# A change to a kernel

A Trainium2 kernel in raw Bass. Each change is traced through the code before it is run; then its result is given, and at the end why.

## The inputs

From the reference program:

~~~python
D_MODEL = 1024
BATCH = 1
SEQ = 512
DEPTH = 2
HEAD_DIM = 64
D_MIX = D_MODEL
DN_HEADS = 6
DN_WIDTH = DN_HEADS * HEAD_DIM
FX_HEADS = 6
FX_WIDTH = FX_HEADS * HEAD_DIM
POOL_GROUPS = 4
POOL_WIDTH = D_MIX - DN_WIDTH - FX_WIDTH
POOL_GROUP_DIM = POOL_WIDTH // POOL_GROUPS
POOL_WINDOWS = (2, 4, 8, 16)
CONV_WIDTH = 4
DN_CHUNK = 64
FX_BLOCK = 128
D_FF = 2816
N_EXPERTS = 8
TOP_K = 2
D_FF_EXPERT = 1536
N_DENSE = (DEPTH + 1) // 2
N_MOE = DEPTH // 2
EPS = 1e-6
N_IN = 4 * DN_WIDTH + 2 * DN_HEADS + 3 * FX_WIDTH + FX_HEADS + POOL_WIDTH
F32 = jnp.float32
DEPTH_2 = 1
CHUNK = 64
N_MEM = 256
A_HEADS = 8
A_HEAD_DIM = 64
A_WIDTH = A_HEADS * A_HEAD_DIM
DECAY_LORA = 64
AAA_LORA = 64
GATE_LORA = 128
LNX_EPS = 64e-5
B_BLOCKS = 8
B_WIDTH = 512
B_BLOCK_DIM = B_WIDTH // B_BLOCKS
B_CONV = 4
LRU_C = 8.0
X_HEADS = 4
X_HEAD_DIM = D_MODEL // X_HEADS
FFN_CONV = 3
NORM_EPS = 1e-6
RWKV_COLS = 3 * A_WIDTH + DECAY_LORA + AAA_LORA + GATE_LORA
_drawn_inputs = setup_inputs
def setup_inputs(seed=0):
    out = dict(first_inputs(seed))
    for name, value in second_inputs(seed + 1).items():
        if name != "x":
            out[name + "_2"] = value
    return out
def setup_inputs(seed=0):
    import zlib
    import numpy as np
    out = dict(_drawn_inputs(seed))
    spreads = {}
    factors = {'fx_qnorm': 3.849,
     'fx_knorm': 3.444,
     'b_in_2': 2.725,
     'k_k_2': 8.0,
     'k_a_2': 3.254,
     'lnx_g_2': 4.09,
     'lnx_b_2': 8.0,
     'conv_b_b_2': 3.892,
     'b_rg_a_2': 8.0,
     'b_rg_x_2': 8.0,
     'norm_x_g_2': 8.0,
     'norm_mem_g_2': 7.849,
     'ffn_conv_b_2': 33.618,
     'norm_ffn_g_2': 8.0}
    for name, (base, spread) in spreads.items():
        noise = np.random.default_rng([zlib.crc32(name.encode()), seed]).standard_normal(out[name].shape)
        drawn = base * np.exp(spread * noise) if base else spread * noise
        out[name] = __import__('jax').numpy.asarray(drawn.astype(out[name].dtype))
    for name, factor in factors.items():
        out[name] = (out[name] * factor).astype(out[name].dtype)
    return out
~~~

## The kernel

This version passes the check below. Parts that the changes do not touch are left out, as marked.

~~~python
import math
from contextlib import ExitStack
import concourse.bass as bass
from concourse import mybir
F32 = mybir.dt.float32
F32R = mybir.dt.float32r
ALU = mybir.AluOpType
ACT = mybir.ActivationFunctionType
AX = mybir.AxisListType
P = 128
T = 512
D = 1024
DT = D // P
TT = T // P
HD = 64
CH = 64
NCH = T // CH
# ... lines 18 to 20 left out
EARLY, EARLY_AT = DT // 2 * 3 * P, 223_200
# ... lines 22 to 31 left out
def turn_identity(m, pe, out, n):
    for _ in range(n):
        pe.transpose(out, m.ident[:, :], m.ident[:, :])
# ... lines 35 to 38 left out
    def sb(self, name, shape, dt=F32):
        self.tensors += 1
        return self.enter_context(self.nc.sbuf_tensor(f"{self.what}_{self.tensors}_{name}", shape, dt))
    def banks(self):
        return self.m.all_banks
    def sem(self, name):
        s = self.m.free_sems.pop() if self.m.free_sems else self.nc.alloc_semaphore(f"{name}_{self.what}_{len(self.sems)}")
        self.sems.append(s)
        return s
# ... lines 48 to 60 left out
        self.root, self.scaled, self.steps, self.opened = root, scaled, steps, opened
# ... lines 62 to 66 left out
        src = ap.rearrange("(k p) -> k p", p=width)
# ... lines 68 to 95 left out
    m.early = Early(m, EARLY_AT)
    m.ident = persist.sb("ident", [P, P])
    m.ones = persist.sb("ones", [P, P])
# ... lines 99 to 101 left out
    m.eps = persist.sb("eps", [P, 1])
# ... lines 103 to 106 left out
    m.act_lo = persist.sb("act_lo", [P, DT, T], F32R)
# ... lines 108 to 111 left out
        ps = ph.banks()
        zeroed, filled, const, masked = ph.sem("zeroed"), ph.sem("filled"), ph.sem("const"), ph.sem("masked")
        x_landed = [ph.sem(f"x_landed{t}") for t in range(TT)]
        turned, copied_even, copied_odd = ph.sem("turned"), ph.sem("copied_even"), ph.sem("copied_odd")
        block = ph.enter_context(nc.Block())
        places, at = [], 0
        for names, src, n, width, twice in params:
# ... lines 119 to 182 left out
    def __init__(self, m, ph, ps, x, gain, hi, lo, n=T, full=None, rstd=None, keep=None):
        self.m, self.x, self.gain, self.hi, self.lo, self.n = m, x, gain, hi, lo, n
# ... lines 185 to 192 left out
                ph.sem(s) for s in ("squared", "added", "added_high", "added_all", "summed", "root"))
# ... lines 194 to 255 left out
        self.tiles, self.hi, self.lo = tiles, hi, lo
        self.rounded, self.done = ph.sem("y_rounded"), ph.sem("y_done")
# ... lines 258 to 292 left out
        self.z, self.logs, self.hi, self.lo = z, logs, hi, lo
        self.rooted, self.scaled, self.rounded, self.done = (ph.sem(f"z_{n}") for n in ("rooted", "scaled", "rounded", "done"))
# ... lines 295 to 297 left out
        act.activation(self.logs, self.logs, ACT.Exp, scale=-0.5).then_inc(self.rooted, 1)
# ... lines 299 to 312 left out
def norm_of(m, gain, hi=None, lo=None, full=None, rstd=None, keep=None):
# ... lines 314 to 320 left out
class Early:
    def __init__(self, m, at):
        self.tile = m.nc.alloc_sbuf_tensor_at("early", [P, EARLY], F32, offset=at)
        self.landed, self.sent = m.nc.alloc_semaphore("early_landed"), 0
    def load(self, sp, sources):
        kt, width, at = sources[0].shape[1], sum(src.shape[2] for src in sources), 0
        for src in sources:
# ... lines 328 to 333 left out
    def __init__(self, groups, nf, load, hi, lo, dve, act=None, kt=DT, n=T, loads=(1, 1), after=None, tiles_a_group=1):
        self.groups, self.nf, self.load, self.hi, self.lo = groups, nf, load, hi, lo
        self.dve, self.act, self.kt, self.n, self.loads = dve, act, kt, n, loads
        self.after, self.tiles_a_group = after, tiles_a_group
        self.taken, self.base, self.begin, self.needs, self.by_rows = None, None, None, None, False
# ... lines 339 to 347 left out
        tiles = self.half(q)
# ... lines 349 to 374 left out
        w_hi = [ph.sb(f"w_hi{s}", [P, slot_size], F32R) for s in range(2)]
        w_lo = [ph.sb(f"w_lo{s}", [P, slot_size], F32R) for s in range(2)]
        ps = ph.banks()
        landed = [[ph.sem(f"landed{s}{q}") for q in range(2)] for s in range(2)]
        first = first and first(ph, ps[:, 7:8])
        rounded, split, full, taken = (ph.sem(s) for s in ("rounded", "split", "full", "taken"))
# ... lines 381 to 392 left out
        at = [[0, 0], [0, 0]]
# ... lines 394 to 418 left out
        parts = [range(0, half_kt), range(half_kt, jobs[0].kt)]
# ... lines 420 to 450 left out
        def walk(eng, split_group, empty, before, then, at_first, after_second, extra, opened=None):
# ... lines 452 to 686 left out
    def act(eng, g, b, n, src=None, func=ACT.Silu):
# ... lines 688 to 725 left out
    m.before = persist.sb("before", [P, CH])
# ... lines 727 to 736 left out
    for base, step, mult in ((0, 1, -HD), (HD - 1, -1, HD)):
# ... lines 738 to 745 left out
    def step(ins):
        nonlocal n
        n += 1
        ins.then_inc(done, 1)
        pool.wait_ge(done, n)
    def keep(view, base, pattern, mult, op=ALU.is_ge, fill=0.0):
        step(pool.affine_select(out=view, in_=view, compare_op=op, fill=fill, base=base, pattern=pattern,
                                channel_multiplier=mult))
# ... lines 754 to 784 left out
        ps = ph.banks()
# ... lines 786 to 978 left out
        ps = ph.banks()
# ... lines 980 to 1098 left out
def turn_part(m, ph, ps, pairs, n=T, banks=8):
    nt = n // P
    tiles = [(src, dst, tile) for src, dst, k in pairs for tile in range(k)]
    turned, kept = ph.sem("turned"), ph.sem("kept")
    def tensor(pe):
        for k, (src, _, tile) in enumerate(tiles):
# ... lines 1105 to 1117 left out
        turn = turn_part(m, ph, ph.banks(), pairs, n)
# ... lines 1119 to 1125 left out
def plain_job(m, w, first, groups, nf, dst, hi=None, lo=None, **more):
# ... lines 1127 to 1134 left out
    return Job(groups, nf, load, hi if hi is not None else m.act_hi, lo if lo is not None else m.act_lo, dve, n=more.get("n", T))
def add_job(m, w, ps, nf=2):
# ... lines 1137 to 1147 left out
HALF = DT // 2
COLS = 3 * P
# ... lines 1150 to 1154 left out
        w_hi = [ph.sb(f"w_hi{s}", [P, HALF, COLS], F32R) for s in range(2)]
        w_lo = [ph.sb(f"w_lo{s}", [P, HALF, COLS], F32R) for s in range(2)]
        ps = ph.banks()
        landed = [ph.sem(f"landed{s}") for s in range(3)]
        norm = first(ph, ps[:, 7:8])
        norm.weights_before = {1: 0, 4: 1}
        rounded, split, full, taken = (ph.sem(s) for s in ("rounded", "split", "full", "taken"))
        part_rounded, part_split = ph.sem("part_rounded"), ph.sem("part_split")
        parts = [slice(0, P), slice(P, COLS)]
# ... lines 1164 to 1168 left out
        bank = lambda g: 4 * (g % 2)
# ... lines 1170 to 1298 left out
def dn_aside(m, ph, ps, taken, l, mix, s, r, fx):
# ... lines 1300 to 1314 left out
    (tap, conv, silu, squared, summed, logged, rooted, normed) = (
        ph.sem(n) for n in ("tap", "conv", "silu", "squared", "summed", "logged", "rooted", "normed"))
    (fsquared, fsummed, flogged, frooted, fnormed) = (
        ph.sem(n) for n in ("fsquared", "fsummed", "flogged", "frooted", "fnormed"))
    g_act, g_dve, rows_done, spread, made, turned, kept = (
        ph.sem(n) for n in ("g_act", "g_dve", "rows_done", "spread", "made", "turned", "kept"))
# ... lines 1321 to 1323 left out
    consts, landed, pooled, p_full, p_kept = (ph.sem(n) for n in ("consts", "landed", "pooled", "p_full", "p_kept"))
# ... lines 1325 to 1377 left out
    def keep(act, n, dst, p, bank=7):
        act.wait_ge(turned, n)
        act.activation(dst[:, :, p * P:(p + 1) * P], ps[:, bank, :].rearrange("p (t n) -> p t n", t=TT), ACT.Copy).then_inc(kept, 1)
    def head_log(act, w, t):
        act.wait_ge(fsummed, 3 * w + t + 1)
        act.activation((fsq_q, fsq_k)[w][:, t, :], ps[:, 3, :], ACT.Ln, scale=(1.0, 1.0 / HD)[w],
                       bias=(eps_q, m.eps)[w][:, 0:1]).then_inc(flogged, 1)
# ... lines 1385 to 1390 left out
    def scalar(act, h):
# ... lines 1392 to 1425 left out
        if h == 8:
            for t in range(6):
                act.wait_ge(summed, t + 1)
                act.activation((sq_q, sq_k)[t // 3][:, t % 3, :], ps[:, 3 + 4 * (t % 2), :], ACT.Ln,
                               bias=m.eps[:, 0:1]).then_inc(logged, 1)
# ... lines 1431 to 1499 left out
    steps = [0]
    def step(dve, ins):
        steps[0] += 1
        ins.then_inc(pooled, 1)
        dve.wait_ge(pooled, steps[0])
    def means(dve, j):
        src, into, other = xp[:, j], spare[:, 0], spare[:, 1]
        for k in range(2 * j + 2):
# ... lines 1508 to 1511 left out
            src, into, other = into, other, into
# ... lines 1513 to 1594 left out
    def turn(pe, src, p, bank=7):
        for t in range(TT):
            last = pe.transpose(ps[:, bank, t * P:(t + 1) * P], src[:, p, t * P:(t + 1) * P], m.ident[:, :])
        last.then_inc(turned, 1)
# ... lines 1599 to 1665 left out
def forget_attention_part(m, ph, ps, r, fx, masked):
    H, PIECES = 6, 6 * TT
    q, k, v, v_tok, o_t, q_even, k_even = fx.q, fx.k, fx.v, fx.v_tok, fx.o, fx.q_even, fx.k_even
    prob, prob_t = (m.nc.alloc_sbuf_tensor_at(m.name(n), [P, DT, T], F32, offset=at) for n, at in (("prob", m.hi_at), ("prob_t", m.lo_at)))
    top, total = ph.sb("top", [P, 2, TT]), ph.sb("total", [P, 2, TT])
    v_turned, v_kept, even_copied, even_own, odd_own, odd_keys = (
        ph.sem(s) for s in ("v_turned", "v_kept", "even_copied", "even_own", "odd_own", "odd_keys"))
    scored, causal, topped, exped, inverse, normed, turned, kept, out_full, out_kept = (
        ph.sem(s) for s in ("scored", "causal", "topped", "exped", "inverse", "normed", "turned", "kept", "out_full", "out_kept"))
# ... lines 1675 to 1802 left out
    part.STEPS = PIECES + LAG + 3
    part.exped, part.kept, part.out_kept, part.PIECES, part.PAIRS = exped, kept, out_kept, PIECES, H // 2
    return part
def dn_core_phase(m, layer, r, fx, ready, then):
    nc = m.nc
    pairs, L = 3, 6
    with Phase(m, "core") as ph:
# ... lines 1810 to 1812 left out
        own = lambda p, k: (x, xt)[k][0:HD, p].rearrange("p k t n -> p (k t n)")
        ps = ph.banks()
# ... lines 1815 to 1817 left out
        low, exped = ph.sem("low"), ph.sem("exped")
# ... lines 1819 to 1823 left out
        weighed, squared, summed, logged, rounded, split = (
# ... lines 1825 to 2067 left out
        def _(dve):
# ... lines 2069 to 2133 left out
            for n, (t, tile) in enumerate(reversed(list(enumerate(ready)))):
                dve.wait_ge(rounded, n + 1)
                dve.tensor_tensor(m.act_lo[:, pairs + t, :], tile, m.act_hi[:, pairs + t, :].bitcast(F32), ALU.subtract).then_inc(split, 1)
# ... lines 2137 to 2147 left out
            dve.wait_ge(squared, pairs)
# ... lines 2149 to 2153 left out
    return [k_major(m.ins["w_in"][l])[:, rows, c:c + n] for c, n in ((2700, 32), (1536, 32), (1542, 32), (2674, 288))]
def first_tile(w, tile=0):
    return [k_major(w)[:, :, tile * P:(tile + 1) * P]]
def mixer(m, l, then, route=None):
# ... lines 2158 to 2165 stand in the diff
        fab = mix.sb("fab", [P, 4, T])
        spread_of = m.nc.alloc_sbuf_tensor_at(m.name("spread_of"), [P, 3, T], F32R, offset=fab_at + T * 4)
        r = Rule()
        r.heads, r.decayed = 6, True
# ... lines 2170 to 2182 left out
            r.last = s.sb("last", [P, 3, NCH])
# ... lines 2184 to 2213 left out
EXPERTS = 8
QUAD = P // 4
SLOTS = P + QUAD
ITEMS = (2 * T + EXPERTS * (SLOTS - 1)) // SLOTS
ITEM_COLS = 16
PICKED = 2 * P
ROUTE_AT = 181_248
class Route:
    EARLY = 6
    GAIN = "norm2_1"
# ... lines 2224 to 2245 stand in the diff
            eng.wait_ge(self.added, k - 1)
# ... lines 2247 to 2270 stand in the diff
        return Part(tensor=lambda pe, j, group, f: None, scalar=scalar, vector=vector, gpsimd=gpsimd)
def route_phase(m, route, x_tok, x_rows, place, lists, table, slots, spare, piece):
    nc = m.nc
    E, N = EXPERTS, ITEM_COLS
    assert ITEMS <= N
    with Phase(m, "route") as ph:
# ... lines 2277 to 2285 stand in the diff
        ints, more_ints = ph.sb("ints", [P, P], mybir.dt.int32), ph.sb("more_ints", [P, 4, QUAD], mybir.dt.int32)
        rows_i, first_i = ph.sb("rows_i", [P, N], mybir.dt.int32), ph.sb("first_i", [P, 1], mybir.dt.int32)
        own_i = ph.sb("own_i", [P, TT, N], mybir.dt.int32)
# ... lines 2289 to 2311 stand in the diff
        def _(pool):
            pool.iota(ints[:, :], [[1, P]], base=1, channel_multiplier=0).then_inc(consts, 1)
            pool.iota(more_ints[:, :, :], [[0, 4], [1, QUAD]], base=P + 1, channel_multiplier=0).then_inc(consts, 1)
            pool.iota(rows_i[:, :], [[1, N]], base=0, channel_multiplier=0).then_inc(consts, 1)
            pool.iota(first_i[:, :], [[0, 1]], base=0, channel_multiplier=1).then_inc(consts, 1)
            pool.iota(own_i[:, :, :], [[P, TT], [0, N]], base=0, channel_multiplier=1).then_inc(consts, 1)
            pool.memset(lower[:, :, :, :], 1.0).then_inc(filled, 1)
            pool.memset(tall[:, :], 0.0).then_inc(filled, 1)
            pool.memset(wide[:, :, :], 0.0).then_inc(filled, 1)
            pool.wait_ge(filled, 3)
            pool.memset(tall[ONE, :], 1.0).then_inc(filled, 1)
            pool.wait_ge(filled, 4)
            pool.affine_select(out=lower[:, :, :, :], in_=lower[:, :, :, :], compare_op=ALU.is_ge, fill=0.0, base=-1,
                               pattern=[[0, TT], [1, E], [-1, E]], channel_multiplier=0).then_inc(filled, 1)
        @block.sync
        def _(sp):
            for t in range(TT):
                sp.wait_ge(kept, 2 * t + 2)
                sp.dma_start(x_rows[t * P:(t + 1) * P, :], x_tok[:, t, :]).then_inc(stored, 16)
# ... lines 2331 to 2359 stand in the diff
                t, half = pieces[n]
                if n >= RING:
                    pe.wait_ge(kept, n - RING + 1)
# ... lines 2363 to 2399 stand in the diff
                                 wide[0:DEEP, :, :].rearrange("p a n -> p (a n)"), start=True, stop=True)
            last.then_inc(made, 1)
            pe.matmul(ps[0:1, 7, 0:N], expert[0:E, :], wide[0:E, 0, :], start=True, stop=True)
            pe.matmul(ps[0:1, 7, N:N + 1], m.ones[0:E, 0:1], tiles[0:E, :], start=True, stop=True).then_inc(made, 1)
        @block.vector
        def _(dve):
            n = 0
            def step(ins):
                nonlocal n
                n += 1
                ins.then_inc(v_done, 1)
# ... lines 2411 to 2424 stand in the diff
            step(dve.tensor_scalar(piece[:, 0:1], spare[:, 0:1], float(QUAD), None, ALU.is_ge))
            for q in (2, 3):
                step(dve.scalar_tensor_tensor(out=piece[:, 0:1], in0=spare[:, 0:1], scalar=float(q * QUAD), in1=piece[:, 0:1],
                                              op0=ALU.is_ge, op1=ALU.add))
            step(dve.tensor_scalar(piece[:, 1:2], piece[:, 0:1], 4.0, None, ALU.add))
            step(dve.tensor_copy(lists[:, :, :, 0], own_i[:, :, :]))
            step(dve.tensor_copy(slots[:, 0:P], ints[:, :]))
# ... lines 2432 to 2449 stand in the diff
            step(dve.tensor_reduce(chosen[:, :, :], above[:, :, :, :], AX.X, ALU.add))
            step(dve.tensor_scalar(chosen[:, :, :], chosen[:, :, :], 2.0, None, ALU.is_lt))
            dve.wait_ge(exped, 1)
# ... lines 2453 to 2472 stand in the diff
            step(dve.tensor_scalar(mine[0:E, :], item[0:E, :], end[0:E, :], None, ALU.is_lt))
            step(dve.tensor_scalar(before[0:E, :], item[0:E, :], begin[0:E, :], None, ALU.is_ge))
            for q, rows in enumerate((RUN, PROB, NTH)):
                step(dve.tensor_tensor(wide[rows, q, :], mine[0:E, :], before[0:E, :], ALU.mult))
            step(dve.tensor_scalar(shift[0:E, :], item[0:E, :], begin[0:E, :], -float(SLOTS), ALU.subtract, ALU.mult))
            step(dve.tensor_tensor(wide[ONE, 0, :], shift[0:E, :], wide[RUN, 0, :], ALU.mult))
            assert n == STEPS["wide"]
            result = lambda q: ps[:, 1, 0:TT * 3 * N].rearrange("p (t a n) -> p t a n", t=TT, a=3)[:, :, q, :]
            dve.wait_ge(made, 1)
# ... lines 2482 to 2485 left out
            dve.wait_ge(made, 2)
            step(dve.tensor_copy(table[0:1, 0:N + 1], ps[0:1, 7, 0:N + 1]))
def experts_phase(m, x_rows, y_rows, place, lists, table, slots, spare, piece, then):
# ... lines 2489 to 2492 left out
    RING = 9
    HALVES = 2 * U
    PLACE_OF = {}
    for q, group in enumerate([(0, 10), (2, 12), (3, 13), (5, 15), (6, 16), (8, 18), (9, 19), (1, 7, 14), (4, 11, 17)]):
# ... lines 2497 to 2502 left out
    SLOT_A, SLOT_B = DT * BANK, 6 * BANK
# ... lines 2504 to 2509 left out
    with Phase(m, "experts") as ph:
# ... lines 2511 to 2514 left out
        w_hi = [ph.sb(f"w_hi{s}", [P, SLOT_A], F32R) for s in range(2)]
        w_lo = [ph.sb(f"w_lo{s}", [P, SLOT_A], F32R) for s in range(2)]
# ... lines 2517 to 2527 left out
        ps = ph.banks()
        landed = [ph.sem(f"landed{s}") for s in range(RING)]
        (rounded, split, used, raw_used, picked, listed, list_kept, rows_asked, xg_turned, xg_rounded, xg_done, weighed, way_step, way_made,
         yo_kept, silu_done, silu_o_done, h_done, h_turned, ht_rounded, ht_done, ho_done, y_kept_first, y_kept_second, y_asked, y_free, all_sent, tile_turned, tile_added) = (
            ph.sem(s) for s in ("rounded", "split", "used", "raw_used", "picked", "listed", "list_kept", "rows_asked", "xg_turned", "xg_rounded",
                                "xg_done", "weighed", "way_step", "way_made", "yo_kept", "silu_done", "silu_o_done", "h_done", "h_turned", "ht_rounded", "ht_done", "ho_done",
                                "y_kept_first", "y_kept_second", "y_asked", "y_free", "all_sent", "tile_turned", "tile_added"))
# ... lines 2535 to 2547 left out
        def _(sp):
            def load(i, v, e):
                c = v % U
                for q in range(2):
                    ring = ring_of(2 * v + q)
# ... lines 2553 to 2620 left out
        def _(act):
            def round_half(i, v, q):
                n = halves(v)
                ring = ring_of(2 * v + q)
# ... lines 2625 to 2663 left out
        def _(dve):
# ... lines 2665 to 2695 left out
            with dve.Fori(0, items(dve)) as i:
                for v in range(U):
# ... lines 2698 to 2710 left out
                    if v == 3:
                        dve.scalar_tensor_tensor(out=way_back[:, 0:2], in0=of_slot[:, :, 2], scalar=0.0, in1=spare[:, :],
                                                 op0=ALU.is_equal, op1=ALU.mult).then_inc(way_step, 1)
# ... lines 2714 to 2730 left out
                    if v in (2, 4, 6):
                        j = v // 2 - 1
                        dve.wait_ge(ht_rounded, i * PAIRS + (j + 1))
                        dve.tensor_tensor(ht_lo[:, 4 * j:4 * j + 4, :], four(2 + j % 2), ht_hi[:, 4 * j:4 * j + 4, :].bitcast(F32),
                                          ALU.subtract).then_inc(ht_done, 1)
# ... lines 2736 to 2738 left out
                dve.tensor_scalar(y[:, BANK:D], ps[:, 7, :], slot_weight[:, 0:1], None, ALU.mult).then_inc(y_kept_second, 1)
# ... lines 2740 to 2750 left out
        def _(pe):
# ... lines 2752 to 2758 left out
            def turn_rows(n):
                pe.wait_ge(rows_landed, n * 32 + 32)
                for b in range(2):
                    for d in range(4 * b, 4 * b + 4):
                        last = pe.transpose(ps[:, b, (d % 4) * P:(d % 4 + 1) * P], xg[:, d * P:(d + 1) * P], m.ident[:, :])
                    last.then_inc(xg_turned, 1)
                for d in range(DT):
                    last = pe.transpose(ps[:, 3, d * QUAD:(d + 1) * QUAD], xg_o[:, d * P:(d + 1) * P], m.ident[0:QUAD, 0:QUAD])
                last.then_inc(xg_turned, 1)
            pe.nop().then_inc(used, 2)
# ... lines 2769 to 2775 stand in the diff
            with pe.Fori(0, items(pe)) as i:
                def turn(j):
                    pe.wait_ge(h_done, i * PAIRS + (j + 2))
                    pe.wait_ge(ht_done, i * PAIRS + (j + 1))
                    if j == 1:
                        pe.wait_ge(list_kept, i * 2 + 4)
                    for a in range(4):
                        pe.transpose(ps[:, 2 + j % 2, a * P:(a + 1) * P], h[:, a * P:(a + 1) * P], m.ident[:, :])
                    pe.transpose(ps[:, 5, 0:P], h_o[:, :], m.ident[:, :]).then_inc(h_turned, 1)
# ... lines 2785 to 2800 left out
                for v in range(U):
                    slot = v % 2
                    kt = DT if v < A else 6
                    first, begin, end = place_in(v)
# ... lines 2805 to 2817 left out
                    for k in range(kt):
                        if k % (kt // 2) == 0:
                            pe.wait_ge(split, i * (2 * U) + (2 * v + k // (kt // 2) + 5))
# ... lines 2821 to 2841 left out
            for c in range(2):
                for t in range(TT):
# ... lines 2844 to 2851 left out
                    for d in range(DT):
                        last = pe.transpose(ps[:, 2 * t + d // 4, (d % 4) * P:(d % 4 + 1) * P], rows_in[c][t][:, d * P:(d + 1) * P], m.ident[:, :])
                    last.then_inc(tile_turned, 1)
def moe_phase(m, route, then):
    x_rows = m.nc.dram_tensor("x_rows", [T, D], F32).ap()
    y_rows = m.nc.dram_tensor("y_rows", [3 * T, D], F32).ap()
    with Phase(m, "moe") as s:
        place, lists = s.sb("place", [P, TT, ITEM_COLS]), s.sb("lists", [P, TT, ITEM_COLS, 3])
# ... lines 2860 to 2866 stand in the diff
class SideTiles:
    def __init__(self, m, gain, rstd, weights, rows, at):
        place = lambda name, shape, offset: m.nc.alloc_sbuf_tensor_at(m.name(name), shape, F32, offset=offset)
        self.m, self.gain, self.rstd, self.weights, self.rows = m, gain, rstd, weights, rows
# ... lines 2871 to 2875 left out
        self.landed, self.stored = ([m.nc.alloc_semaphore(f"{n}{q}") for q in range(2)] for n in ("side_landed", "side_stored"))
        self.weighted, self.full, self.kept, self.scaled = (
            m.nc.alloc_semaphore(n) for n in ("side_weighted", "side_full", "side_kept", "side_scaled"))
    def load(self, sp, n):
        if n >= 2:
            sp.wait_ge(self.full, n - 1)
        sp.dma_start(self.w[n % 2][:, :, :], self.weights(n)).then_inc(self.landed[n % 2], 16)
    def store(self, sp, n):
        sp.wait_ge(self.scaled, n + 1)
        sp.dma_start(self.rows[:, n, :], self.stage[n % 2][:, :]).then_inc(self.stored[n % 2], 16)
    def weigh(self, pool):
        for k in range(DT):
            pool.tensor_scalar(self.h[k], self.m.xT[:, k, :], col(self.m, self.gain, k), None, ALU.mult).then_inc(self.weighted, 1)
    def tensor(self, pe, ps, n, steps=range(DT)):
        for k in steps:
            if n == 0:
                pe.wait_ge(self.weighted, k + 1)
            if k == 0:
                pe.wait_ge(self.landed[n % 2], 16 * (n // 2 + 1))
# ... lines 2895 to 2897 left out
            if k == DT - 1:
                last.then_inc(self.full, 1)
    def keep(self, act, ps, n):
        act.wait_ge(self.full, n + 1)
        if n >= 2:
            act.wait_ge(self.stored[n % 2], 16 * (n // 2))
        act.activation(self.stage[n % 2][:, :], ps[:, 6 + n % 2, :], ACT.Copy).then_inc(self.kept, 1)
# ... lines 2905 to 2907 left out
def rg_part(m, ph, ps, px, py, hi, lo, rg_w, gx, mult, lora_kept):
# ... lines 2909 to 2913 left out
    gelu, out, landed, conv, lam_a, lam_v, full, sig, v_done, a_done = (
        ph.sem(s) for s in ("gelu", "out", "landed", "conv", "lam_a", "lam_v", "full", "sig", "v_done", "a_done"))
    lam_cols = m.params[:, m.columns["lru_lambda"]:m.columns["lru_lambda"] + N]
    def sync(sp):
        for w, src in ((wa, "w_rg_a_2"), (wx, "w_rg_x_2")):
            sp.dma_start(w[:, :, :], i[src][0].rearrange("(j k) c d -> (k c) j d", k=2)).then_inc(landed, 16)
# ... lines 2920 to 2991 left out
        def step(ins):
            nonlocal n
            n += 1
            ins.then_inc(v_done, 1)
            dve.wait_ge(v_done, n)
# ... lines 2997 to 3011 left out
def shift_beside(m, ph, rw, job, at):
# ... lines 3013 to 3015 left out
    parts = [(13, 12, 11, 10), (9, 8, 7, 6), (5, 4, 3, 2), (1, 0)]
    hooks = [(1, 0), (1, 1), (2, 0), (2, 1)]
    def vector(dve, j, g):
# ... lines 3019 to 3021 left out
        tiles = parts[n]
# ... lines 3023 to 3094 left out
class LoraWeights:
    def __init__(self, m, at):
# ... lines 3097 to 3099 left out
        self.landed = m.nc.alloc_semaphore("lora_landed")
# ... lines 3101 to 3105 left out
def lora_part(m, ph, ps, rw, ld, a, g, lora):
    wa, wg = lora.wa, lora.wg
    full, kept, scaled = (ph.sem(s) for s in ("lora_full", "lora_kept", "lora_scaled"))
# ... lines 3109 to 3160 left out
    def step(self, dve, ins):
        self.n += 1
        ins.then_inc(self.done, 1)
        dve.wait_ge(self.done, self.n)
# ... lines 3165 to 3211 left out
def rw_scale_part(m, ph, rw, run, e, kk, b, bd, kd, last):
    N = 4
    r, k = rw[:, 0:4], rw[:, 4:8]
    v_done = ph.sem("v_done")
    chunks = lambda x: x.rearrange("p j (c t) -> p j c t", t=CH)
    def vector(dve):
        n = 0
        def step(ins):
            nonlocal n
            n += 1
            ins.then_inc(v_done, 1)
            dve.wait_ge(v_done, n)
# ... lines 3224 to 3230 left out
        for j in range(N):
            end = last[:, j, :].unsqueeze(2).to_broadcast([P, NCH, CH])
# ... lines 3233 to 3235 left out
def rw_scale_and_turn_phase(m, rw, run, e, kk, b, bd, kd, v, r, side):
    N = 4
    with Phase(m, "rw_scale") as ph:
        ps = ph.banks()
        scale = rw_scale_part(m, ph, rw, run, e, kk, b, bd, kd, r.last)
        turned, kept = ph.sem("turned"), ph.sem("kept")
        block = ph.enter_context(m.nc.Block())
        tiles = [(v, r.v_tok, j, 0) for j in range(N)] + [(kk, r.a_tok, j, 1) for j in range(N)]
# ... lines 3244 to 3540 left out
def cross_attention_phase(m, q, k, v_tok, o_t, then):
    nc = m.nc
    H, M = 4, 256
    with Phase(m, "cross") as ph:
        prob, prob_t = ph.sb("prob", [P, 2, TT, M]), ph.sb("prob_t", [P, 2, 2, T])
        top, total = ph.sb("top", [P, 2, TT]), ph.sb("total", [P, 2, TT])
        ps = ph.banks()
        scored, topped, exped, inverse, normed, turned, kept, out_full, out_kept = (
# ... lines 3549 to 3555 left out
        def _(pe):
# ... lines 3557 to 3563 left out
            def turn(h):
                pe.wait_ge(normed, TT * (h + 1))
                for j in range(2):
                    if h:
                        pe.wait_ge(kept, 2 * (h - 1) + j + 1)
                    for i in range(TT):
                        last = pe.transpose(ps[:, 4 + j, i * P:(i + 1) * P], prob[:, h % 2, i, j * P:(j + 1) * P], m.ident[:, :])
                    last.then_inc(turned, 1)
# ... lines 3572 to 3619 left out
        def _(act):
# ... lines 3621 to 3628 left out
            def keep(h):
                for j in range(2):
                    act.wait_ge(turned, 2 * h + j + 1)
                    if h >= 2:
                        act.wait_ge(out_full, 2 * (h - 1))
                    act.activation(prob_t[:, h % 2, j, :], ps[:, 4 + j, :], ACT.Copy).then_inc(kept, 1)
# ... lines 3635 to 3649 left out
def cross_mixer(m, q, k, mem_hi, mem_lo, o_at):
    i = m.ins
    M = 256
# ... lines 3653 to 3668 left out
def conv_ffn_phase(m, last):
# ... lines 3670 to 3672 left out
    def all_jobs(ph, ps, norm):
        buffers, conv, wide, result = swiglu_buffers(ph, half), ph.sb("conv", [P, T]), ph.sb("wide", [P, T]), []
# ... lines 3675 to 3753 left out
            def turn(n):
                half, t = pieces[n]
                for k in range(4):
                    if t == 0 and 4 * half + k in LATE:
                        pe.wait_ge(weighted, 4 * half + k - last.EARLY + 1)
                    one = pe.transpose(ps[:, n, k * P:(k + 1) * P], h[:, 4 * half + k, t * P:(t + 1) * P], m.ident[:, :])
                one.then_inc(turned, 1)
# ... lines 3761 to 3818 left out
~~~

## The check

Each version is built for the chip and then run in the instruction-level simulator with its race detector on. The run must end, and the outputs must be finite and agree with the reference within bounds. A version can fail by a data race, a semaphore race, a deadlock, NaN or inf, wrong values, a read of memory that it has not written, or a refusal by the build. The simulator fills memory that was never written with NaN and refuses most reads of bytes that still belong to an earlier tile.

## Change 1, to the kernel above

~~~diff
--- before.py
+++ after.py
@@ -2158,8 +2158,6 @@
     w = m.ins["w_in"][l]
     with Phase(m, "mix") as mix:
         dn = mix.sb("dn", [P, 12, T])
-        if route:
-            route.place_rest(-(-m.nc.sbuf_base // 32) * 32)
         fxp = mix.sb("fxp", [P, 9, T])
         xp = mix.sb("xp", [P, 2, T])
         fab_at = -(-m.nc.sbuf_base // 32) * 32
@@ -2224,22 +2222,12 @@
     def __init__(self, m):
         self.m = m
         self.h = m.nc.alloc_sbuf_tensor_at("route_h", [P, DT, T], F32, offset=ROUTE_AT)
-        self.hi = m.nc.alloc_sbuf_tensor_at("route_hi", [P, DT, T], F32R, offset=ROUTE_AT + DT * T * 4)
-        self.ring = m.nc.alloc_sbuf_tensor_at("route_sq", [P, 3, T], F32, offset=ROUTE_AT + 2 * DT * T * 4)
-        self.squared, self.added, self.weighted, self.rounded, self.split = (
-            m.nc.alloc_semaphore(f"route_{n}") for n in ("squared", "added", "weighted", "rounded", "split"))
-    def place_rest(self, at):
-        self.end = at + self.EARLY * T * 4
-        self.early_lo = self.m.nc.alloc_sbuf_tensor_at("route_lo", [P, self.EARLY, T], F32R, offset=at)
-    def lo(self, k):
-        return self.early_lo[:, k, :] if k < self.EARLY else self.m.act_lo[:, k, :]
+        self.ring = m.nc.alloc_sbuf_tensor_at("route_sq", [P, 3, T], F32, offset=ROUTE_AT + DT * T * 4)
+        self.squared, self.added, self.weighted = (m.nc.alloc_semaphore(f"route_{n}") for n in ("squared", "added", "weighted"))
     def square(self, act, k):
         if k > 2:
             act.wait_ge(self.added, k - 2)
         act.activation(self.ring[:, 1 + k % 2 if k else 0, :], self.m.xT[:, k, :], ACT.Square).then_inc(self.squared, 1)
-    def round(self, act, k):
-        act.wait_ge(self.weighted, k + 1)
-        act.activation(self.hi[:, k, :], self.h[:, k, :], ACT.Copy).then_inc(self.rounded, 1)
     def add(self, eng, k):
         eng.wait_ge(self.squared, k + 1)
         if k > 1:
@@ -2247,24 +2235,17 @@
         eng.tensor_tensor(self.ring[:, 0, :], self.ring[:, 0, :], self.ring[:, 1 + k % 2, :], ALU.add).then_inc(self.added, 1)
     def weigh(self, dve, k):
         dve.tensor_scalar(self.h[:, k, :], self.m.xT[:, k, :], col(self.m, self.GAIN, k), None, ALU.mult).then_inc(self.weighted, 1)
-    def rest(self, dve, k):
-        dve.wait_ge(self.rounded, k + 1)
-        dve.tensor_tensor(self.lo(k), self.h[:, k, :], self.hi[:, k, :].bitcast(F32), ALU.subtract).then_inc(self.split, 1)
     def aside(self, job):
         def scalar(act, j, group):
             if group >= 1:
                 act.wait_ge(job.taken, job.base + group)
                 for k in (2 * group - 2, 2 * group - 1):
                     self.square(act, k)
-                    self.round(act, k)
         def vector(dve, j, group):
             if group >= 1:
                 dve.wait_ge(job.taken, job.base + group)
                 for k in (2 * group - 2, 2 * group - 1):
                     self.weigh(dve, k)
-            if group >= 2:
-                for k in (2 * group - 4, 2 * group - 3):
-                    self.rest(dve, k)
         def gpsimd(pool):
             for k in range(1, self.EARLY):
                 self.add(pool, k)
@@ -2277,9 +2258,7 @@
         h, acc = route.h, route.ring[:, 0, :]
         w = m.early.view(DT, E)
         w_landed = m.early.sent
-        w_hi, w_lo = ph.sb("w_hi", [P, DT, E], F32R), ph.sb("w_lo", [P, DT, E], F32R)
-        root_tok = ph.sb("root_tok", [P, TT])
-        by_expert = ph.sb("by_expert", [E, T])
+        root_tok, length_tok, no_root = ph.sb("root_tok", [P, TT]), ph.sb("length_tok", [P, TT]), ph.sb("no_root", [P, 1])
         logits, prob, chosen = (ph.sb(n, [P, TT, E]) for n in ("logits", "prob", "chosen"))
         top = ph.sb("top", [P, TT])
         above, ties, lower = (ph.sb(n, [P, TT, E, E]) for n in ("above", "ties", "lower"))
@@ -2289,23 +2268,23 @@
         item, expert = ph.sb("item", [P, N]), ph.sb("expert", [P, 1])
         chosen_t, run = ph.sb("chosen_t", [P, T]), ph.sb("run", [P, T])
         tall, wide = ph.sb("tall", [P, T]), ph.sb("wide", [P, 3, N])
-        tiles, more, begin, end = (ph.sb(n, [P, 1]) for n in ("tiles", "more", "begin", "end"))
+        LIMITS = -(-T // SLOTS)
+        tiles, begin, end = (ph.sb(n, [P, 1]) for n in ("tiles", "begin", "end"))
+        limits, more = (ph.sb(n, [P, LIMITS]) for n in ("limits", "more"))
         mine, shift, before = (ph.sb(n, [P, N]) for n in ("mine", "shift", "before"))
         RUN, PROB, NTH, ONE = (slice(32 * q, 32 * q + E) for q in range(4))
         DEEP = 3 * 32 + E
         ps = ph.banks()
-        (consts, filled, parts, summed, root, full, by_expert_done, logits_full, centred, exped, turned, kept, stored) = (
-            ph.sem(n) for n in ("consts", "filled", "parts", "summed", "root", "full", "by_expert_done", "logits_full", "centred", "exped",
-                                "turned", "kept", "stored"))
-        v_done, t_full, prob_kept, nth_full, ended, made = (
-            ph.sem(n) for n in ("v_done", "t_full", "prob_kept", "nth_full", "ended", "made"))
+        consts, filled, summed, root, logits_full, centred, exped, turned, kept, stored = (
+            ph.sem(n) for n in ("consts", "filled", "summed", "root", "logits_full", "centred", "exped", "turned", "kept", "stored"))
+        v_done, t_full, chosen_kept, prob_kept, nth_full, nth_kept, ended, made = (
+            ph.sem(n) for n in ("v_done", "t_full", "chosen_kept", "prob_kept", "nth_full", "nth_kept", "ended", "made"))
         block = ph.enter_context(nc.Block())
         pieces = [(t, half) for t in range(TT) for half in range(2)]
         RING = 5
         LATE = range(route.EARLY, DT)
-        LIMITS = range(SLOTS, T, SLOTS)
         STEPS, n = {}, 0
-        for name, steps in (("prob", 11 + 2 + 2 * TT + 8), ("chosen_t", 1), ("tiles", 2 + 2 * len(LIMITS)), ("wide", 11)):
+        for name, steps in (("root", 12 + 2), ("prob", 2 + 4 + 4), ("tiles", 3), ("wide", 10)):
             n += steps
             STEPS[name] = n
         @block.gpsimd
@@ -2331,29 +2310,31 @@
             sp.wait_ge(stored, 16 * TT)
         @block.scalar
         def _(act):
-            act.wait_ge(m.early.landed, w_landed)
-            act.activation(w_hi[:, :, :], w, ACT.Copy).then_inc(parts, 1)
             for k in LATE:
-                route.round(act, k)
                 route.square(act, k)
+            act.activation(no_root[:, :], m.ones[:, 0:1], ACT.Sqrt)
             act.wait_ge(summed, 1)
-            act.activation(root_tok[:, :], ps[:, 0, 0:TT], ACT.Ln, scale=1.0 / D, bias=m.eps[:, 0:1]).then_inc(root, 1)
-            act.wait_ge(root, 1)
-            act.activation(root_tok[:, :], root_tok[:, :], ACT.Exp, scale=-0.5).then_inc(root, 1)
-            act.wait_ge(root, 2)
+            act.activation(length_tok[:, :], ps[:, 0, 0:TT], ACT.Sqrt, scale=1.0 / D, bias=m.eps[:, 0:1]).then_inc(root, 1)
+            act.wait_ge(v_done, STEPS["root"])
             def keep(some):
                 for n in some:
                     t, half = pieces[n]
                     act.wait_ge(turned, n + 1)
                     act.activation(x_tok[:, t, half * BANK:(half + 1) * BANK], ps[:, 2 + n % RING, :], ACT.Copy,
                                    scale=root_tok[:, t:t + 1]).then_inc(kept, 1)
-            keep(range(0, 3))
-            act.wait_ge(centred, 1)
+            keep(range(0, 1))
+            act.wait_ge(centred, 3)
             act.activation(prob[:, :, :], prob[:, :, :], ACT.Exp).then_inc(exped, 1)
-            keep(range(3, 8))
+            keep(range(1, 4))
+            act.wait_ge(t_full, 1)
+            act.activation(chosen_t[0:E, :], ps[0:E, 0, :], ACT.Copy).then_inc(chosen_kept, 1)
             act.wait_ge(t_full, 2)
             act.wait_ge(filled, 5)
             act.activation(tall[PROB, :], ps[0:E, 1, :], ACT.Copy).then_inc(prob_kept, 1)
+            keep(range(4, 6))
+            act.wait_ge(nth_full, 1)
+            act.activation(tall[NTH, :], ps[0:E, 7, :], ACT.Copy).then_inc(nth_kept, 1)
+            keep(range(6, 8))
         @block.tensor
         def _(pe):
             def turn(n):
@@ -2363,37 +2344,36 @@
                 for k in range(4):
                     last = pe.transpose(ps[:, 2 + n % RING, k * P:(k + 1) * P], h[:, 4 * half + k, t * P:(t + 1) * P], m.ident[:, :])
                 last.then_inc(turned, 1)
-            turn_identity(m, pe, ps[:, 2, 0:P], 10)
-            pe.wait_ge(parts, 2)
+            pe.wait_ge(m.early.landed, w_landed)
             for k in range(DT):
-                pe.wait_ge(route.split, k + 1)
-                pe.matmul(ps[0:E, 1, :], w_lo[:, k, :], route.hi[:, k, :], start=k == 0, stop=False)
-                pe.matmul(ps[0:E, 1, :], w_hi[:, k, :], route.lo(k), start=False, stop=False)
-                last = pe.matmul(ps[0:E, 1, :], w_hi[:, k, :], route.hi[:, k, :], start=False, stop=k == DT - 1)
-            last.then_inc(full, 1)
+                pe.wait_ge(route.weighted, k + 1)
+                for t in range(TT):
+                    last = pe.matmul(ps[:, 7, t * E:(t + 1) * E], h[:, k, t * P:(t + 1) * P], w[:, k, :], start=k == 0 and t == 0,
+                                     stop=k == DT - 1 and t == TT - 1, skip_group_check=True)
+            last.then_inc(logits_full, 1)
+            for n in range(2):
+                turn(n)
             pe.wait_ge(route.added, DT - 1)
             for t in range(TT):
                 last = pe.matmul(ps[:, 0, t:t + 1], acc[:, t * P:(t + 1) * P], m.ones[:, 0:1], start=True, stop=True)
             last.then_inc(summed, 1)
-            pe.wait_ge(by_expert_done, 1)
-            for t in range(TT):
-                last = pe.transpose(ps[:, 7, t * E:(t + 1) * E], by_expert[:, t * P:(t + 1) * P], m.ident[0:E, 0:E])
-            last.then_inc(logits_full, 1)
-            for n in range(8):
+            for n in range(2, 5):
                 turn(n)
-            turn_identity(m, pe, ps[:, 1, 0:P], 22)
+            pe.wait_ge(root, 1)
+            turn_identity(m, pe, ps[:, 1, 0:P], 6)
             pe.wait_ge(v_done, STEPS["prob"])
-            pe.wait_ge(root, 1)
             for b, src in enumerate((chosen, prob)):
                 for t in range(TT):
                     last = pe.transpose(ps[0:E, b, t * P:(t + 1) * P], src[:, t, :], m.ident[:, :])
                 last.then_inc(t_full, 1)
-            pe.wait_ge(v_done, STEPS["chosen_t"])
+            pe.wait_ge(chosen_kept, 1)
             pe.matmul(ps[0:E, 7, :], m.upto[0:E, 0:E], chosen_t[0:E, :], start=True, stop=True).then_inc(nth_full, 1)
             pe.wait_ge(v_done, STEPS["tiles"])
             pe.matmul(ps[0:E, 0, 0:1], m.upto[0:E, 0:E], tiles[0:E, :], start=True, stop=True).then_inc(ended, 1)
+            for n in range(5, 8):
+                turn(n)
             pe.wait_ge(prob_kept, 1)
-            turn_identity(m, pe, ps[:, 1, 0:P], 24)
+            pe.wait_ge(nth_kept, 1)
             pe.wait_ge(v_done, STEPS["wide"])
             for t in range(TT):
                 last = pe.matmul(ps[:, 1, t * 3 * N:(t + 1) * 3 * N], tall[0:DEEP, t * P:(t + 1) * P],
@@ -2411,14 +2391,8 @@
                 dve.wait_ge(v_done, n)
             for k in LATE:
                 route.weigh(dve, k)
-            dve.wait_ge(parts, 1)
-            dve.tensor_tensor(w_lo[:, :, :], w, w_hi[:, :, :].bitcast(F32), ALU.subtract).then_inc(parts, 1)
-            for k in range(route.EARLY - 2, DT):
-                route.rest(dve, k)
             for k in LATE:
                 route.add(dve, k)
-            dve.wait_ge(full, 1)
-            dve.tensor_copy(by_expert[:, :], ps[0:E, 1, :]).then_inc(by_expert_done, 1)
             dve.wait_ge(consts, 5)
             step(dve.tensor_copy(spare[:, 0:1], first_i[:, :]))
             step(dve.tensor_scalar(spare[:, 1:2], spare[:, 0:1], float(P), None, ALU.add))
@@ -2432,18 +2406,22 @@
             step(dve.tensor_copy(slots[:, P:PICKED].rearrange("p (c n) -> p c n", c=4), more_ints[:, :, :]))
             step(dve.tensor_copy(item[:, :], rows_i[:, :]))
             step(dve.tensor_copy(expert[:, :], first_i[:, :]))
+            step(dve.tensor_scalar(limits[:, :], item[:, 0:LIMITS], float(SLOTS), None, ALU.mult))
             dve.wait_ge(logits_full, 1)
-            dve.wait_ge(root, 2)
-            step(dve.tensor_tensor(logits[:, :, :], ps[:, 7, 0:TT * E].rearrange("p (t e) -> p t e", t=TT),
-                                   root_tok[:, :].unsqueeze(2).to_broadcast([P, TT, E]), ALU.mult))
-            step(dve.tensor_reduce(top[:, :], logits[:, :, :], AX.X, ALU.max))
-            dve.tensor_tensor(prob[:, :, :], logits[:, :, :], top[:, :].unsqueeze(2).to_broadcast([P, TT, E]),
-                              ALU.subtract).then_inc(centred, 1)
-            for t in range(TT):
-                own = logits[:, t, :].unsqueeze(2).to_broadcast([P, E, E])
-                other = logits[:, t, :].unsqueeze(1).to_broadcast([P, E, E])
-                step(dve.tensor_tensor(above[:, t], other, own, ALU.is_gt))
-                step(dve.tensor_tensor(ties[:, t], other, own, ALU.is_equal))
+            step(dve.tensor_copy(logits[:, :, :], ps[:, 7, 0:TT * E].rearrange("p (t e) -> p t e", t=TT)))
+            dve.wait_ge(root, 1)
+            step(dve.reciprocal(root_tok[:, :], length_tok[:, :]))
+            assert n == STEPS["root"]
+            spread = lambda ap: ap.unsqueeze(2).to_broadcast([P, TT, E])
+            dve.tensor_reduce(top[:, :], logits[:, :, :], AX.X, ALU.max).then_inc(centred, 1)
+            dve.wait_ge(centred, 1)
+            dve.tensor_tensor(prob[:, :, :], logits[:, :, :], spread(top[:, :]), ALU.subtract).then_inc(centred, 1)
+            dve.wait_ge(centred, 2)
+            dve.tensor_tensor(prob[:, :, :], prob[:, :, :], spread(root_tok[:, :]), ALU.mult).then_inc(centred, 1)
+            own = logits[:, :, :].unsqueeze(3).to_broadcast([P, TT, E, E])
+            other = logits[:, :, :].unsqueeze(2).to_broadcast([P, TT, E, E])
+            step(dve.tensor_tensor(above[:, :, :, :], other, own, ALU.is_gt))
+            step(dve.tensor_tensor(ties[:, :, :, :], other, own, ALU.is_equal))
             dve.wait_ge(filled, 5)
             step(dve.tensor_tensor(ties[:, :, :, :], ties[:, :, :, :], lower[:, :, :, :], ALU.mult))
             step(dve.tensor_tensor(above[:, :, :, :], above[:, :, :, :], ties[:, :, :, :], ALU.add))
@@ -2453,20 +2431,15 @@
             step(dve.tensor_tensor(prob[:, :, :], prob[:, :, :], chosen[:, :, :], ALU.mult))
             step(dve.tensor_reduce(top[:, :], prob[:, :, :], AX.X, ALU.add))
             step(dve.reciprocal(top[:, :], top[:, :]))
-            step(dve.tensor_tensor(prob[:, :, :], prob[:, :, :], top[:, :].unsqueeze(2).to_broadcast([P, TT, E]), ALU.mult))
+            step(dve.tensor_tensor(prob[:, :, :], prob[:, :, :], spread(top[:, :]), ALU.mult))
             assert n == STEPS["prob"]
             dve.wait_ge(t_full, 1)
-            step(dve.tensor_copy(chosen_t[0:E, :], ps[0:E, 0, :]))
-            assert n == STEPS["chosen_t"]
-            step(dve.tensor_tensor_scan(run[0:E, :], m.ones[0:E, 0:1].to_broadcast([E, T]), chosen_t[0:E, :], 0.0, ALU.mult, ALU.add))
-            step(dve.tensor_scalar(tiles[0:E, :], run[0:E, T - 1:T], 0.0, None, ALU.is_gt))
-            for limit in LIMITS:
-                step(dve.tensor_scalar(more[0:E, :], run[0:E, T - 1:T], float(limit), None, ALU.is_gt))
-                step(dve.tensor_tensor(tiles[0:E, :], tiles[0:E, :], more[0:E, :], ALU.add))
+            step(dve.tensor_tensor_scan(run[0:E, :], m.ones[0:E, 0:1].to_broadcast([E, T]), ps[0:E, 0, :], 0.0, ALU.mult, ALU.add))
+            step(dve.tensor_scalar(more[0:E, :], limits[0:E, :], run[0:E, T - 1:T], None, ALU.is_lt))
+            step(dve.tensor_reduce(tiles[0:E, :], more[0:E, :], AX.X, ALU.add))
             assert n == STEPS["tiles"]
+            dve.wait_ge(chosen_kept, 1)
             step(dve.tensor_tensor(tall[RUN, :], run[0:E, :], chosen_t[0:E, :], ALU.mult))
-            dve.wait_ge(nth_full, 1)
-            step(dve.tensor_copy(tall[NTH, :], ps[0:E, 7, :]))
             dve.wait_ge(ended, 1)
             step(dve.tensor_copy(end[0:E, :], ps[0:E, 0, 0:1]))
             step(dve.tensor_tensor(begin[0:E, :], end[0:E, :], tiles[0:E, :], ALU.subtract))
@@ -2769,7 +2742,7 @@
             pe.nop().then_inc(raw_used, HALVES)
             pe.nop().then_inc(h_turned, 1)
             pe.nop().then_inc(silu_done, 1)
-            turn_identity(m, pe, ps[:, 7, 0:P], 22)
+            turn_identity(m, pe, ps[:, 7, 0:P], 10)
             list_slots(0)
             turn_identity(m, pe, ps[:, 7, 0:P], 52)
             turn_rows(0)
@@ -2860,7 +2833,6 @@
         table, slots = s.sb("table", [1, ITEM_COLS + 1], mybir.dt.int32), s.sb("slots", [P, PICKED])
         spare, piece = s.sb("spare", [P, 2]), s.sb("piece", [P, 2])
         with Phase(m, "moe2") as s2:
-            s2.sb("rest_of_route", [P, -(-(route.end - m.nc.sbuf_base) // 4)])
             x_tok = s2.sb("x_tok", [P, TT, D])
             route_phase(m, route, x_tok, x_rows, place, lists, table, slots, spare, piece)
         experts_phase(m, x_rows, y_rows, place, lists, table, slots, spare, piece, then)
~~~

### Trace

1. The diff, hunk by hunk.
 - `mixer`: the `route.place_rest` call goes.
 - `Route`: `hi`, `early_lo`, `rounded`, `split`, `round`, `rest` go; `ring` moves to `ROUTE_AT + DT * T * 4`.
 - `aside`: the calls to `round` and `rest` go.
 - `route_phase` tensors: `w_hi`, `w_lo`, `by_expert` go; `length_tok`, `no_root`, `limits` are added; `more` widens to 4 columns; `STEPS` and the semaphores change.
 - ScalarE: Sqrt for the length, copies to `chosen_t` and `tall[NTH]`, a new order of `keep`.
 - PE: logits directly in bank 7, turns split 2 + 3 + 3.
 - VectorE: reciprocal, three `centred` steps, 4-D comparisons, a scan from PSUM, vector limits.
 - Experts: 22 identity turns become 10.
 - `moe_phase`: the padding tile goes.

2. Space. `route_h` occupies 181,248 to 197,632, and the ring 197,632 to 203,776. That range was `route_hi`, reserved by the passing code until 214,016. `square(0)` now writes there first, after `act.wait_ge(job.taken, job.base + group)` with group 1. The old `round(0)` followed the same wait, so its first write came under the same gate. The early tile at 223,200 is not reached.

3. Does dropping `rest_of_route` put `x_tok` on live bytes? The padding ended at `route.end`, the end of `route_lo`, which no longer exists. `x_tok` begins lower, after `piece`, and `h` and the ring stand far above at 181,248. The region has lost its tenant.

4. Logits. PE waits `m.early.landed`, then `route.weighted >= k + 1`. At k=0, t=0, start is set on bank 7 with 128 output rows, clearing the written bits of the whole bank in all quadrants. At t=1..3 the matmuls without start meet clear bits in columns 8..31 and overwrite. At k=1..7 all four accumulate, and stop is at k=7, t=3. The Trainium skill's PSUM page allows one first flag per bank with disjoint columns. Operands are both F32: `h` stationary at 128 columns, `w` moving at 8. `logits_full` follows the last matmul.

5. Sum of squares. `LATE` is 6, 7. ScalarE's `square(6)` waits added 4 and `square(7)` waits added 5. VectorE's `add(6)` waits squared 7 and added 5, `add(7)` waits squared 8 and added 6. PE waits added 7 before reading `acc`. Ring slots 1 and 2 alternate, and each rewrite follows the add that read the slot.

6. Step counts. `spare` gives 2, `piece` 3 then 1, `lists` 1, `slots` 2, `item` 1, `expert` 1: 11, and `limits` makes 12. The logits copy is 13 and the reciprocal 14, equal to `STEPS["root"]`. The prob group is above, ties, ties product, above sum, chosen sum, chosen test, product, sum, reciprocal, product: 10. Tiles is scan, more, reduce: 3. Wide is RUN, end, begin, mine, before, three products, shift, ONE: 10. All asserts hold.

7. Values. `limits` is 0, 160, 320, 480 (`LIMITS` = ceil(512/160) = 4). `limits < run` summed equals the old count, including the greater-than-zero test. Ranking raw logits keeps the order because the root is positive. `own` with `unsqueeze(3)` and `other` with `unsqueeze(2)` keep the old orientation; the broadcast has three free dimensions beside the partition. The exponent receives (logits − top) × root, as before.

8. VectorE ordering. `top` is read after `centred` 1, `prob` after `centred` 2, and `root_tok` after its step wait at 14. ScalarE waits `centred` 3 before Exp, and VectorE reads `prob` after `exped`. ScalarE uses `root_tok` only after `v_done` 14. `no_root` reads `m.ones`, a persistent tensor, and has no reader.

9. Could the three engines block each other? PE turns 0 to 4 into banks 2 to 6 with no `kept` wait, so `keep(0)` and `keep(1:4)` have their turns. ScalarE then reaches `chosen_kept` once `t_full` is 1. PE does the NTH matmul and waits for the tiles step, which needs only `t_full`. Turns 5, 6, 7 need kept 1, 2, 3, and kept is already 4. `keep(4:6)` needs turned 6, issued before PE waits `nth_kept`. `prob_kept` precedes `keep(4:6)`. The chain advances.

10. Banks over time. Bank 0: PE waits root 1 before transposing `chosen` over the sum ScalarE read. The `ended` matmul into bank 0 waits `chosen_kept` and the tiles step, so both readers are finished. Bank 1: the result waits `prob_kept`. Bank 7: the NTH matmul waits the prob step, after the logits copy; the final expert matmul waits `nth_kept`.

11. Is anything unordered in bank 0? ScalarE does `act.activation(chosen_t[0:E, :], ps[0:E, 0, :], ACT.Copy)` after `t_full` 1, and VectorE scans `ps[0:E, 0, :]` after the same `t_full` 1. Neither waits for the other. Both only read, so no bytes can change under either, and the simulated result is the same in any order. The Trainium skill's PSUM page warns that on silicon even two reads of one bank and quadrant collide. That exposure is real here when ScalarE has finished `keep(1:4)` in time. Whether the check's detector counts two reads as a conflict is not settled by the code.

12. Transfers into `tall`. ScalarE writes rows 32..39 after `filled` 5 and rows 64..71 later; VectorE writes rows 0..7, having waited `filled` 5 earlier. Rows are disjoint, and the last matmul waits `prob_kept`, `nth_kept` and `v_done`. `chosen_t` is read by PE and VectorE after `chosen_kept`. The scan has one PSUM input, which VectorE may take.

13. Weighing. Every write-to-read pair has a wait, the counts match and no cycle appears. The riskiest new access is the shared read of bank 0; its later overwrite is closed by `pe.wait_ge(chosen_kept, 1)` and the tiles wait. A conflict report on two reads remains the chief danger, and a pass is somewhat likelier.

Verdict before the run: it passes the check (chance of passing: 62 in 100).

### Result

The version failed with a data race.

~~~text
PsumBankConflict: PSUM bank conflict (core 0): Activation READ(psum) and the earlier DVE READ(psum) both use PSUM bank 0, partitions 0-31, and nothing orders them: the earlier instruction is DVE instruction #874 and engine Activation is only synchronized with DVE instructions through #873.
Prior Instruction I-10615 : DVE TensorScalarPtr wait:S[split_proj_6_12]>=1 out=[dt.float32@route_22_19_run_set:[[512, 8], [1, 512]]] in=[dt.float32@keep_1_2_ones_set:[[128, 8], [0, 512]], 0, dt.float32@psum_set:[[4096, 8], [1, 512]]] op0=AluOpType.mult reverse0=False op1=AluOpType.add reverse1=False apply_transpose=False is_tensor_scalar_addr=False is_scalar_tensor_tensor=True is_tensor_tensor_scan=True negate_second_output=False  update:S[rounded_proj_6_11]++1
Current Instruction I-10420 : ACT Activation wait:S[split_proj_6_12]>=1 out=[dt.float32@route_22_18_chosen_t_set:[[512, 8], [1, 512]]] in=[dt.float32@psum_set:[[4096, 8], [1, 512]], 0, 1, 0] func=ActivationFunctionType.Copy  update:S[full_proj_6_13]++1
~~~

## Trying a fix

Step 11 found this pair: ScalarE's I-10420 copies bank 0 into `chosen_t` while VectorE's I-10615, the scan (#874), reads it; only VectorE work through #873 is ordered. The scan must wait for `chosen_kept`; delaying the copy instead would also delay PE's NTH matmul.

~~~diff
--- before.py
+++ after.py
@@ -2434,10 +2434,9 @@
             step(dve.tensor_tensor(prob[:, :, :], prob[:, :, :], spread(top[:, :]), ALU.mult))
             assert n == STEPS["prob"]
-            dve.wait_ge(t_full, 1)
+            dve.wait_ge(chosen_kept, 1)
             step(dve.tensor_tensor_scan(run[0:E, :], m.ones[0:E, 0:1].to_broadcast([E, T]), ps[0:E, 0, :], 0.0, ALU.mult, ALU.add))
             step(dve.tensor_scalar(more[0:E, :], limits[0:E, :], run[0:E, T - 1:T], None, ALU.is_lt))
             step(dve.tensor_reduce(tiles[0:E, :], more[0:E, :], AX.X, ALU.add))
             assert n == STEPS["tiles"]
-            dve.wait_ge(chosen_kept, 1)
             step(dve.tensor_tensor(tall[RUN, :], run[0:E, :], chosen_t[0:E, :], ALU.mult))
             dve.wait_ge(ended, 1)
~~~

The copy itself waits for `t_full` 1, so `chosen_kept` orders the scan after both the transposes and ScalarE's read. No step count or tile changes. No cycle arises: ScalarE reaches the copy after `keep(range(1, 4))`, whose turns 1 to 4 are already issued and whose `centred` and `root` inputs precede the scan. The remaining risk is a second fault that this conflict hid, such as the new space layout or values; the other bank handovers look closed. Chance of passing: 86 in 100.

The patched version passed the check.

The pass confirms that the missing order between the two readers was the fault and that no second one showed in the check; the patched version was not run on a chip. The patch cures it: the scan now follows ScalarE's copy. In the argument before the run, `keep(range(1, 4))` takes turns 1 to 3, not 1 to 4; they are issued before the transposes of `chosen`, so the conclusion stands. It gives up starting the scan at `t_full` 1, which also holds back the `tiles` step. Letting ScalarE's copy wait for the scan would also order the pair.

## Why change 1 failed

Two engines' accesses to one PSUM bank and quadrant need an order even when both are reads. The Trainium skill's PSUM page measured ScalarE-read with VectorE-read raising `PSUM_COLLISION` and mostly returning wrong data, so a chip would be exposed whenever the reads overlap. Before the change, VectorE alone read the transposed `chosen` in bank 0 and scanned its SBUF copy.

The trace in hindsight. Step 11 reached the exact pair, then left it open: "Both only read, so no bytes can change under either" and "Whether the check's detector counts two reads as a conflict is not settled by the code." It had itself noted that the skill page counts two reads. The lines it traced already showed no wait of either read on the other.

The same step made the exposure depend on ScalarE finishing `keep(1:4)` "in time". That matters for an overlap on a chip; the check objects to the missing order alone. Step 13 repeated the misjudgement by calling a pass likelier. Step 10 checked only overwrites, and those of bank 0 are indeed closed by the `root` wait, `chosen_kept` and the tiles wait. The counts in step 6 and the turn waits in step 9 hold on recount.

To carry over. When a change lets a second engine access a PSUM bank, check that waits, direct or through other engines, order the two engines' accesses in every quadrant they share, since even ScalarE and VectorE reads of one bank and quadrant conflict although neither changes a byte.
